# A change to a kernel

A Trainium2 kernel in Tile. Each change is traced through the code before it is run; then its result is given, and at the end why.

## The inputs

From the reference program:

~~~python
D_MODEL = 2048
BATCH = 1
SEQ = 256
DEPTH = 2
N_A_LAYERS = DEPTH // 2
N_B_LAYERS = DEPTH - N_A_LAYERS
GM_WIDTH = 2 * D_MODEL
GM_GROUPS = 16
GM_GROUP_DIM = GM_WIDTH // GM_GROUPS
CHUNK = 128
N_HEADS = 16
QK_NOPE_DIM = 128
QK_ROPE_DIM = 64
V_HEAD_DIM = 128
Q_LORA_RANK = 512
KV_LORA_RANK = 512
ATTN_WIDTH = N_HEADS * V_HEAD_DIM
ROPE_THETA = 10000.0
Q_BLOCK = 128
EPS = 1e-6
kernel_name = "yoco_gmlp_mla_adaln_trunk"
_drawn_inputs = setup_inputs
def setup_inputs(seed: int = 0) -> dict:
    key = jax.random.key(seed)
    ks = iter(jax.random.split(key, 32))
    D = D_MODEL
    def nrm(shape, std):
        return std * jax.random.normal(next(ks), shape, jnp.float32)
    return {
        "x": nrm((BATCH, SEQ, D), 1.0),
        "c": nrm((BATCH, D), 1.0),
        "ada_w": nrm((DEPTH, D, 3 * D), 0.5 * D ** -0.5),
        "ada_b": nrm((DEPTH, 3 * D), 0.02),
        "norm_g": 1.0 + nrm((DEPTH, D), 0.02),
        "a_w_in": nrm((N_A_LAYERS, D, 3 * GM_WIDTH), D ** -0.5),
        "a_ln_g": 1.0 + nrm((N_A_LAYERS, GM_WIDTH), 0.02),
        "a_ln_b": nrm((N_A_LAYERS, GM_WIDTH), 0.02),
        "a_w_s": nrm((N_A_LAYERS, GM_GROUPS, CHUNK, CHUNK), CHUNK ** -0.5),
        "a_b_s": 1.0 + nrm((N_A_LAYERS, GM_GROUPS, CHUNK), 0.1),
        "a_w_out": nrm((N_A_LAYERS, GM_WIDTH, D), GM_WIDTH ** -0.5),
        "kv_ada_w": nrm((D, 2 * D), 0.5 * D ** -0.5),
        "kv_ada_b": nrm((2 * D,), 0.02),
        "kv_norm_g": 1.0 + nrm((D,), 0.02),
        "kv_w_dkv": nrm((D, KV_LORA_RANK + QK_ROPE_DIM), D ** -0.5),
        "kv_g_kva": 1.0 + nrm((KV_LORA_RANK,), 0.02),
        "kv_w_ukv": nrm((KV_LORA_RANK, N_HEADS * (QK_NOPE_DIM + V_HEAD_DIM)), KV_LORA_RANK ** -0.5),
        "kv_g_kn": 1.0 + nrm((QK_NOPE_DIM,), 0.02),
        "kv_g_kr": 1.0 + nrm((QK_ROPE_DIM,), 0.02),
        "b_w_in": nrm((N_B_LAYERS, D, Q_LORA_RANK + ATTN_WIDTH), D ** -0.5),
        "b_g_qa": 1.0 + nrm((N_B_LAYERS, Q_LORA_RANK), 0.02),
        "b_w_uq": nrm((N_B_LAYERS, Q_LORA_RANK, N_HEADS * (QK_NOPE_DIM + QK_ROPE_DIM)), Q_LORA_RANK ** -0.5),
        "b_g_qn": 1.0 + nrm((N_B_LAYERS, QK_NOPE_DIM), 0.02),
        "b_g_qr": 1.0 + nrm((N_B_LAYERS, QK_ROPE_DIM), 0.02),
        "b_w_out": nrm((N_B_LAYERS, ATTN_WIDTH, D), ATTN_WIDTH ** -0.5),
    }
def setup_inputs(seed=0):
    import zlib
    import numpy as np
    out = dict(_drawn_inputs(seed))
    spreads = {}
    factors = {'ada_b': 3.776,
     'norm_g': 8.0,
     'a_ln_g': 8.0,
     'a_ln_b': 8.0,
     'a_b_s': 3.811,
     'kv_ada_b': 8.0,
     'kv_norm_g': 8.0,
     'kv_g_kva': 22.108,
     'kv_g_kn': 24.571,
     'kv_g_kr': 31.771,
     'b_g_qa': 8.0,
     'b_g_qn': 26.149,
     'b_g_qr': 34.051}
    for name, (base, spread) in spreads.items():
        noise = np.random.default_rng([zlib.crc32(name.encode()), seed]).standard_normal(out[name].shape)
        drawn = base * np.exp(spread * noise) if base else spread * noise
        out[name] = __import__('jax').numpy.asarray(drawn.astype(out[name].dtype))
    for name, factor in factors.items():
        out[name] = (out[name] * factor).astype(out[name].dtype)
    return out
~~~

## The kernel

This version passes the check below.

~~~python
from collections import deque
from contextlib import ExitStack, nullcontext
import concourse.bass as bass
import concourse.tile as tile
from concourse import mybir
from concourse._compat import with_exitstack
from concourse.masks import make_identity
F32 = mybir.dt.float32
F32R = mybir.dt.float32r
AF = mybir.ActivationFunctionType
ALU = mybir.AluOpType
AX = mybir.AxisListType
PSUM = bass.MemoryType.PSUM
P = 128
D = 2048
S = 256
NT = S // P
GW = 2 * D
GROUPS = 16
DN = 128
DR = 64
DV = 128
R = 512
EPS = 1e-6
KD = D // P
NB = 1024
NEG = -3.0e38
VEC_COLS = ["norm_g0", "norm_g1", "kv_norm_g", "kva", "qa", "gqn", "gkn", "bs", "bsh0", "bsc0", "bga0", "bsh1", "bsc1", "bga1", "bshk", "bsck"]
VEC_W = [KD, KD, KD, R // P, R // P, 1, 1, GROUPS] + 8 * [KD]
DQ = DN + DR
SCALE = float(DQ) ** -0.5
STAGES = (1, 1, 2, 2, 2)
TAIL = 1
AQ = 0.8
BQ = 0.7
EARLY = 4
MM = 4
BANKS = ({"mb": 2, "aux": 2}, {"mb": 1, "aux": 3}, {"tr": 1, "aux": 3})
SCRATCH = {"a": 4, "b": 4, "pair": 4, "h": 2, "sq": 2, "rm": 2}
LEAD = 2
STOP = 12
START = 3
CQ = 1.0
FQ = 0.5
QLEAD = 1
class Banks:
    def __init__(self, tc):
        self.tc, self.phase, self.ctx = tc, -1, ExitStack()
        self.mm = self.ctx.enter_context(tc.tile_pool(name="psm", bufs=MM, space=PSUM))
        self.sub = ExitStack()
        self.next()
    def next(self):
        self.sub.close()
        self.phase += 1
        self.n = -1
        self.split = BANKS[self.phase]
        self.pool = self.sub.enter_context(self.tc.tile_pool(name=f"ps{self.phase}", bufs=1, space=PSUM))
    def close(self):
        self.sub.close()
        self.ctx.close()
    def tile(self, tag, name):
        if tag == "mm":
            self.n += 1
            if self.n % (MM + self.split.get("mb", 0)) < MM:
                return self.mm.tile([P, 512], F32, tag=tag, name=name)
            tag = "mb"
        tag = tag if tag in self.split else "aux"
        return self.pool.tile([P, 512], F32, tag=tag, name=name, bufs=self.split[tag])
@with_exitstack
def trunk_kernel(ctx: ExitStack, tc: tile.TileContext, a: dict, out: bass.AP):
    nc = tc.nc
    ctx.enter_context(tc.manual_schedule(engines={nc.sync.engine}))
    const = ctx.enter_context(tc.tile_pool(name="const", bufs=1))
    big = ctx.enter_context(tc.tile_pool(name="big", bufs=13))
    wraw = ctx.enter_context(tc.tile_pool(name="wraw", bufs=4))
    wsp = ctx.enter_context(tc.tile_pool(name="wsp", bufs=4))
    tmp = ctx.enter_context(tc.tile_pool(name="tmp", bufs=2))
    sml = ctx.enter_context(tc.tile_pool(name="sml", bufs=4))
    banks = Banks(tc)
    ctx.callback(banks.close)
    def slot(name, dtype=F32):
        return big.tile([P, 2048], dtype, tag="big", name=name)
    def scratch(shape, name, tag="a", dtype=F32):
        return tmp.tile(shape, dtype, tag=tag, name=name, bufs=SCRATCH[tag])
    def bank(name, tag="aux"):
        return banks.tile(tag, name)
    crow = slot("crow")
    nc.sync.dma_start(crow[0:1, :], a["c"])
    xt = []
    for t in range(NT):
        x_sb = slot(f"x{t}")
        nc.sync.dma_start(x_sb, a["x"][t * P:(t + 1) * P, :])
        xt.append(x_sb)
    vec = const.tile([P, sum(VEC_W)], F32, name="vec")
    nc.sync.dma_start(vec, a["vecs"])
    col, o = {}, 0
    for n, w in zip(VEC_COLS, VEC_W):
        col[n] = vec[:, o:o + w]
        o += w
    s_b = slot("s_b")
    nc.scalar.activation(crow[0:1, :], crow[0:1, :], AF.Silu)
    nc.gpsimd.partition_broadcast(s_b, crow[0:1, :])
    ident = const.tile([P, P], F32, name="ident")
    make_identity(nc, ident)
    ones = const.tile([P, P], F32, name="ones")
    nc.vector.memset(ones, 1.0)
    nhalf = const.tile([P, 4], F32, name="nhalf")
    nc.vector.memset(nhalf, -0.5)
    def rstd_of(ms, n, scale=1.0):
        t = sml.tile([P, 4], F32, tag="rs0", name="rs0")
        r = sml.tile([P, 4], F32, tag="rs1", name="rs1")
        nc.vector.tensor_scalar(out=t[:, :n], in0=ms, scalar1=scale, scalar2=EPS, op0=ALU.mult, op1=ALU.add)
        nc.gpsimd.tensor_tensor(out=r[:, :n], in0=t[:, :n], in1=nhalf[:, :n], op=ALU.pow)
        return r[:, :n]
    def squares(dst, src, tag="sq"):
        j = scratch([P, src.shape[-1]], "sq", tag)
        nc.scalar.activation(j, src, AF.Square, accum_out=dst)
    def rms_rstd(pieces):
        n = len(pieces)
        ss = sml.tile([P, 4], F32, tag="ss4", name="ss4")
        for i, p in enumerate(pieces):
            squares(ss[:, i:i + 1], p, "a")
        return rstd_sum(ss, n, sum(p.shape[-1] for p in pieces))
    def rstd_sum(ss, n, width):
        if n > 1:
            sq = sml.tile([P, 1], F32, tag="ss1", name="ss1")
            nc.vector.tensor_reduce(out=sq, in_=ss[:, :n], axis=AX.X, op=ALU.add)
        else:
            sq = ss[:, 0:1]
        return rstd_of(sq, 1, 1.0 / width)
    def split(src, hi, lo):
        nc.scalar.copy(hi, src)
        nc.vector.tensor_tensor(out=lo, in0=src, in1=hi.bitcast(F32), op=ALU.subtract)
    hold = [None]
    class Ada:
        def __init__(self, name, w, c0):
            self.w, self.c0, self.k, self.name = w, c0, 0, name
            self.col = const.tile([P, KD], F32, name="col_" + name)
        def step(self):
            k, n = self.k, self.name
            r0 = self.c0 + k * P
            t = wraw.tile([P, D], F32, tag="raw", name="araw")
            nc.sync.dma_start(t, self.w[r0:r0 + P, :])
            o = self.col[:, k:k + 1]
            with tc.issue_after(hold[0].ins) if hold[0] else nullcontext():
                nc.vector.tensor_tensor_reduce(out=t, in0=t, in1=s_b, scale=1.0, scalar=col["b" + n][:, k:k + 1], op0=ALU.mult, op1=ALU.add, accum_out=o)
            if n.startswith("sc"):
                g = col[{"sc0": "norm_g0", "sc1": "norm_g1", "sck": "kv_norm_g"}[n]][:, k:k + 1]
                nc.vector.scalar_tensor_tensor(out=o, in0=o, scalar=1.0, in1=g, op0=ALU.add, op1=ALU.mult)
            self.k += 1
    ada_w, kvw = a["ada_wT"], a["kv_ada_wT"]
    ada = {
        "sh0": Ada("sh0", ada_w[0], 0), "sc0": Ada("sc0", ada_w[0], D), "ga0": Ada("ga0", ada_w[0], 2 * D),
        "sh1": Ada("sh1", ada_w[1], 0), "sc1": Ada("sc1", ada_w[1], D), "ga1": Ada("ga1", ada_w[1], 2 * D),
        "shk": Ada("shk", kvw, 0), "sck": Ada("sck", kvw, D),
    }
    background = [n for k in range(KD) for n in ("ga0",)] + [n for k in range(KD) for n in ("sh1", "sc1")] + \
                 [n for k in range(KD) for n in ("shk", "sck")] + [n for k in range(KD) for n in ("ga1",)]
    quota = [0.0]
    def bg(amount):
        quota[0] += amount
        while quota[0] >= 1.0 and background:
            quota[0] -= 1.0
            ada[background.pop(0)].step()
    def bg_until(left):
        while len(background) > left:
            ada[background.pop(0)].step()
    def gate_rows(n):
        g = slot("gate")
        for i in range(4):
            p = bank("px")
            for j in range(4):
                d = scratch([P, P], "diag", "rm")
                k = i * 4 + j
                nc.scalar.activation(d, ident, AF.Identity, scale=ada[n].col[:, k:k + 1])
                nc.tensor.matmul(p[:, j * P:(j + 1) * P], lhsT=ones, rhs=d, start=True, stop=True)
            nc.scalar.copy(g[:, i * 512:(i + 1) * 512], p)
        return g
    class Norm:
        def __init__(self, xt, name):
            self.xt = xt
            self.ts = [slot(f"{name}T{i}") for i in range(2)]
            self.st = [sml.tile([P, 4], F32, tag="st4", name="st4") for _ in range(NT)]
            self.rb = const.tile([P, S], F32, name=name + "rb")
        def chunk(self, t, q):
            src = self.xt[t][:, q * 512:(q + 1) * 512]
            squares(self.st[t][:, q:q + 1], src, "a")
            p = bank("px")
            for j in range(4):
                nc.tensor.transpose(p[:, j * P:(j + 1) * P], src[:, j * P:(j + 1) * P], ident)
            dst = self.ts[q // 2].rearrange("p (k t) -> p k t", t=S)[:, (q % 2) * 4:(q % 2) * 4 + 4, t * P:(t + 1) * P]
            nc.scalar.copy(dst, p.rearrange("p (k t) -> p k t", t=P))
        def finish(self, t):
            r = rstd_sum(self.st[t], 4, D)
            d = scratch([P, P], "diag", "rm")
            nc.vector.tensor_scalar_mul(d, ident, r)
            p = bank("px")
            nc.tensor.matmul(p[:, :P], lhsT=ones, rhs=d, start=True, stop=True)
            nc.scalar.copy(self.rb[:, t * P:(t + 1) * P], p[:, :P])
        def h(self, n, k, hi, lo, t0=0, t1=S):
            src = self.ts[k // 8][:, (k % 8) * S + t0:(k % 8) * S + t1]
            h = scratch([P, S], "h", "h")[:, :t1 - t0]
            b = ada["sh" + n].col[:, k:k + 1]
            nc.vector.scalar_tensor_tensor(out=h, in0=src, scalar=ada["sc" + n].col[:, k:k + 1], in1=self.rb[:, t0:t1], op0=ALU.mult, op1=ALU.mult)
            nc.scalar.activation(hi, h, AF.Identity, bias=b)
            return nc.vector.scalar_tensor_tensor(out=lo, in0=h, scalar=b, in1=hi.bitcast(F32), op0=ALU.add, op1=ALU.subtract)
    def small_pair():
        return [scratch([P, 2, S], g, "pair", F32R) for g in ("shi", "slo")]
    class H:
        def __init__(self, name):
            self.s = [[slot(f"{name}{'hl'[w]}{i}", F32R) for i in range(2)] for w in range(2)]
        def at(self, w, k):
            return self.s[w][k // 8][:, (k % 8) * S:(k % 8 + 1) * S]
        def lhs(self, kk):
            return lambda c, w: self.at(w, 2 * kk + c)
    def load_split(w, kk, n, nk=2):
        raw = wraw.tile([P, nk, n], F32, tag="raw", name="raw")
        nc.sync.dma_start(raw, w[kk * nk * P:(kk + 1) * nk * P, :].rearrange("(c p) n -> p c n", p=P))
        per = max(1, NB // n) if n < NB else 1
        parts = []
        for c0 in range(0, nk, per):
            hi = wsp.tile([P, per, n], F32R, tag="hi", name="hi")
            lo = wsp.tile([P, per, n], F32R, tag="lo", name="lo")
            split(raw[:, c0:c0 + per, :], hi, lo)
            parts += [(hi[:, c, :], lo[:, c, :]) for c in range(per)]
        return parts
    def mms(ps, t, lh, wt, widths, first, last):
        for c, (hi, lo) in enumerate(wt):
            for which, rhss in ((0, (hi, lo)), (1, (hi,))):
                lt = lh(c, which)[:, t * P:(t + 1) * P]
                for rhs in rhss:
                    off = 0
                    for i, wd in enumerate(widths):
                        nc.tensor.matmul(ps[i][:, :wd], lhsT=lt, rhs=rhs[:, off:off + wd],
                                         start=(first and c == 0 and which == 0 and rhs is hi),
                                         stop=(last and c == len(wt) - 1 and which == 1))
                        off += wd
    later = deque()
    def drive(items):
        items = iter(items)
        nxt = next(items, None)
        ready = nxt[0]() if nxt else None
        while nxt:
            cur, got = nxt, ready
            nxt = next(items, None)
            late = len(cur) > 3
            if nxt and not late:
                ready = nxt[0]()
            cur[1](got)
            if nxt and late:
                ready = nxt[0]()
            cur[2]()
            if later:
                later.popleft()()
    class Block:
        def __init__(self, lhs, w, nkk, widths, evac):
            self.lhs, self.w, self.nkk, self.widths, self.evac = lhs, w, nkk, widths, evac
            self.n = sum(widths)
            self.ps = None
            self.first = None
        def prepare(self, kk):
            return lambda: (load_split(self.w, kk, self.n), self.lhs(kk))
        def compute(self, kk, last=False):
            def f(got):
                fresh = self.ps is None
                if fresh:
                    if self.first:
                        self.first()
                    self.ps = [[bank("pm", "mm") for _ in self.widths] for _ in range(NT)]
                for t in range(NT):
                    mms(self.ps[t], t, got[1], got[0], self.widths, fresh, last or kk == self.nkk - 1)
            return f
        def close(self, evac=None, t=None):
            for t_ in range(NT) if t is None else (t,):
                for i, wd in enumerate(self.widths):
                    (evac or self.evac)(t_, i, self.ps[t_][i][:, :wd])
            if t is None:
                self.ps = None
        def items(self, quota=0.0, tail=0, after=None, before=None, then=None, start=0, stop=99):
            n = self.nkk - tail
            for kk in range(n):
                def post(kk=kk):
                    if kk == self.nkk - 1:
                        self.close()
                    if start <= kk < stop:
                        bg(quota)
                yield self.prepare(kk), self.compute(kk), post
            if tail:
                kks = range(n, self.nkk)
                def prep():
                    got = [self.prepare(kk)() for kk in kks]
                    if before:
                        before()
                    return got
                def comp(got):
                    for t in range(NT):
                        for j, kk in enumerate(kks):
                            mms(self.ps[t], t, got[j][1], got[j][0], self.widths, False, kk == self.nkk - 1)
                        self.close(t=t)
                        if after:
                            after(t)
                def post():
                    if then:
                        then()
                    bg(quota * tail if n < stop else 0.0)
                yield (prep, comp, post, "late") if then else (prep, comp, post)
    norm0 = Norm(xt, "x")
    for t in range(NT):
        for q in range(4):
            norm0.chunk(t, q)
        norm0.finish(t)
    h0 = H("h")
    w_in = a["a_w_in"]
    vt = [slot(f"v{i}").rearrange("p (t n) -> p t n", t=NT) for i in range(4)]
    sz = [None] * 4
    ut = slot("u0").rearrange("p (t n) -> p t n", t=NT)
    vst = const.tile([P, NT, 8, 6], F32, name="vst")
    def piece(tl, t, n):
        return tl[:, t, n * 512:(n + 1) * 512]
    def ev_v(i, t, n, ps):
        dst = piece(vt[i], t, n)
        nc.scalar.activation(dst, ps, AF.Gelu_apprx_tanh)
        nc.vector.bn_stats(vst[:, t, i * 2 + n, :], dst)
    def ev_z(i, t, n, ps):
        nc.scalar.activation(piece(sz[i], t, n), ps, AF.Silu)
    def uz(i, t, n, ps):
        u = scratch([P, 512], "ug")
        nc.scalar.activation(u, ps, AF.Gelu_apprx_tanh)
        y = piece(sz[i], t, n)
        nc.vector.tensor_tensor(out=y, in0=y, in1=u, op=ALU.mult)
    def in_block(which, i, evac):
        c0 = {"u": 0, "v": GW, "z": 2 * GW}[which] + i * NB
        return Block(h0.lhs, w_in[:, c0:c0 + NB], KD // 2, [512, 512], evac)
    sz[0] = slot("sz0").rearrange("p (t n) -> p t n", t=NT)
    blocks = [[in_block("v", i, None), vt[i], lambda t, n, ps, i=i: ev_v(i, t, n, ps)] for i in range(4)]
    blocks.append([in_block("z", 0, None), sz[0], lambda t, n, ps: ev_z(0, t, n, ps)])
    blocks.append([in_block("u", 0, None), ut, lambda t, n, ps: uz(0, t, n, ps)])
    def modulate(k):
        ada["sh0"].step()
        ada["sc0"].step()
        norm0.h("0", k, h0.at(0, k), h0.at(1, k))
    spilled = set()
    def spill(b, part):
        seen = b in spilled
        spilled.add(b)
        def ev(t, n, ps):
            p = piece(part, t, n)
            if seen:
                nc.vector.tensor_tensor(out=p, in0=ps, in1=p, op=ALU.add)
            else:
                nc.scalar.copy(p, ps)
        b.close(ev)
    def settle(b, part, fin):
        def ev(t, n, ps):
            p = piece(part, t, n)
            nc.vector.tensor_tensor(out=p, in0=ps, in1=p, op=ALU.add)
            fin(t, n, p)
        b.close(ev)
    def startup():
        order, kk0 = blocks if len(STAGES) % 2 else blocks[::-1], 0
        for s, width in enumerate(STAGES):
            final = s == len(STAGES) - 1
            ahead = [] if final else list(range(2 * (kk0 + width), 2 * (kk0 + width + STAGES[s + 1])))
            n, total, given = 0, width * len(order), 0
            for bi, (b, part, fin) in enumerate(order):
                stay = not final and bi == len(order) - 1
                for j in range(width):
                    n += 1
                    want = min(len(ahead), -(-len(ahead) * (n + LEAD) // total))
                    ks, given = ahead[given:want], max(given, want)
                    def post(b=b, part=part, fin=fin, end=j == width - 1, stay=stay, final=final, ks=ks):
                        if end and final:
                            settle(b, part, fin)
                        elif end and not stay:
                            spill(b, part)
                        if final:
                            bg(FQ)
                        for k in ks:
                            modulate(k)
                    yield b.prepare(kk0 + j), b.compute(kk0 + j, last=not stay and j == width - 1), post
            order = order[::-1]
            kk0 += width
    for k in range(2 * STAGES[0]):
        modulate(k)
    wsh = {}
    def spatial_weights():
        w = slot("wsT")
        nc.sync.dma_start(w, a["wsT"])
        wsh["T"] = w.rearrange("p (g t) -> p g t", t=P)
        nc.gpsimd.affine_select(out=wsh["T"], in_=wsh["T"], pattern=[[0, GROUPS], [1, P]], compare_op=ALU.is_ge, fill=0.0, base=0, channel_multiplier=-1)
        for t in range(NT):
            mv = sml.tile([P, 2], F32, tag="vmv", name="vmv")
            nc.vector.bn_aggr(mv, vst[:, t].rearrange("p a b -> p (a b)"))
            vr.append((mv, rstd_of(mv[:, 1:2], 1)))
    vr = []
    def ln_v(i, n):
        gb = []
        for w in ("a_ln_g", "a_ln_b"):
            row = scratch([1, 512], "lnrow", "b")
            c0 = i * NB + n * 512
            nc.sync.dma_start(row, a[w][:, c0:c0 + 512])
            g = scratch([P, 512], "lnb", "b")
            nc.gpsimd.partition_broadcast(g, row)
            gb.append(g)
        for t in range(NT):
            v = piece(vt[i], t, n)
            nc.vector.scalar_tensor_tensor(out=v, in0=v, scalar=vr[t][0][:, 0:1], in1=gb[0], op0=ALU.subtract, op1=ALU.mult)
            nc.vector.scalar_tensor_tensor(out=v, in0=v, scalar=vr[t][1], in1=gb[1], op0=ALU.mult, op1=ALU.add)
    yT = [None] * 4
    def mix(i, t, n):
        if yT[i] is None:
            yT[i] = slot(f"yT{i}").rearrange("p (f t) -> p f t", t=S)
        y = piece(sz[i], t, n)
        pmix = bank("pmix")
        for j in range(2):
            g = i * 4 + n * 2 + j
            nc.tensor.matmul(pmix[:, j * 256:(j + 1) * 256], lhsT=wsh["T"][:, g, :], rhs=piece(vt[i], t, n)[:, j * 256:(j + 1) * 256], start=True, stop=True)
        for j in range(2):
            g = i * 4 + n * 2 + j
            sl = slice(j * 256, (j + 1) * 256)
            nc.vector.scalar_tensor_tensor(out=y[:, sl], in0=pmix[:, sl], scalar=col["bs"][:, g:g + 1], in1=y[:, sl], op0=ALU.add, op1=ALU.mult)
        pt = bank("pt")
        for j in range(4):
            nc.tensor.transpose(pt[:, j * P:(j + 1) * P], y[:, j * P:(j + 1) * P], ident)
        nc.scalar.copy(yT[i][:, n * 4:n * 4 + 4, t * P:(t + 1) * P], pt.rearrange("p (f t) -> p f t", t=P))
    def rest_of_block(i):
        for n in range(2):
            later.append(lambda n=n: ln_v(i, n))
        for n in range(2):
            for t in range(NT):
                later.append(lambda n=n, t=t: mix(i, t, n))
    def gmlp():
        yield from startup()
        spatial_weights()
        attention_constants()
        rest_of_block(0)
        for i in range(1, 4):
            sz[i] = slot(f"sz{i}").rearrange("p (t n) -> p t n", t=NT)
            b = in_block("z", i, lambda t, n, ps, i=i: ev_z(i, t, n, ps))
            if i == 1:
                b.first = banks.next
            yield from b.items(AQ)
            yield from in_block("u", i, lambda t, n, ps, i=i: uz(i, t, n, ps)).items(AQ)
            rest_of_block(i)
        yield from project()
    def lhs_split(src2):
        def f(kk):
            hi, lo = small_pair()
            split(src2(kk), hi, lo)
            return lambda c, w: (hi, lo)[w][:, c, :]
        return f
    x1 = [slot(f"x1_{t}") for t in range(NT)]
    def residual(dst, x, c0, ps, gate):
        nc.vector.tensor_tensor(out=dst, in0=ps, in1=gate[:, c0:c0 + 512], op=ALU.mult)
        nc.vector.tensor_tensor(out=dst, in0=dst, in1=x, op=ALU.add)
    norm1 = Norm(x1, "z")
    gate0 = []
    def project():
        for i in range(2):
            xr = {}
            def ev_o(t, n, ps, i=i, xr=xr):
                c0 = i * NB + n * 512
                if not gate0:
                    gate0.append(gate_rows("ga0"))
                residual(x1[t][:, c0:c0 + 512], xr[t, n], c0, ps, gate0[0])
                norm1.chunk(t, 2 * i + n)
            def fetch(i=i, xr=xr):
                for t in range(NT):
                    for n in range(2):
                        c0 = i * NB + n * 512
                        xr[t, n] = scratch([P, 512], "xr", "b")
                        nc.sync.dma_start(xr[t, n], a["x"][t * P:(t + 1) * P, c0:c0 + 512])
            b = Block(lhs_split(lambda kk: yT[kk // 4][:, (kk % 4) * 2:(kk % 4) * 2 + 2, :]), a["a_w_out"][:, i * NB:(i + 1) * NB], GW // P // 2, [512, 512], ev_o)
            yield from b.items(AQ, tail=TAIL, after=early1 if i else None, then=late1 if i else None, before=fetch, stop=STOP if i else 99)
    at = {}
    def attention_constants():
        cs = scratch([P, NT, DR], "cs", "h")
        nc.sync.dma_start(cs, a["rope"])
        gr = scratch([P, 2, DR], "gr", "h")
        nc.sync.dma_start(gr, a["g_rope"].partition_broadcast(P))
        rc = const.tile([P, 2, NT, DR], F32, name="rc")
        rs = const.tile([P, 2, NT, DR], F32, name="rs")
        mask = const.tile([P, S], F32, name="mask")
        gqk = const.tile([P, 1], F32, name="gqk")
        nc.gpsimd.memset(mask, 0.0)
        nc.gpsimd.affine_select(out=mask[:, P:], in_=mask[:, P:], pattern=[[-1, P]], compare_op=ALU.is_ge, fill=NEG, base=0, channel_multiplier=1)
        for w in range(2):
            for t in range(NT):
                for h in range(2):
                    sl = slice(h * 32, (h + 1) * 32)
                    nc.gpsimd.tensor_tensor(out=rc[:, w, t, sl], in0=cs[:, t, 0:32], in1=gr[:, w, sl], op=ALU.mult)
                    nc.gpsimd.tensor_tensor(out=rs[:, w, t, sl], in0=cs[:, t, 32:64], in1=gr[:, w, sl], op=ALU.mult)
        nc.gpsimd.tensor_tensor(out=gqk, in0=col["gqn"], in1=col["gkn"], op=ALU.mult)
        at.update(rc=rc, rs=rs, mask=mask, gqk=gqk)
    def rope(dst, src, w, t, nh):
        c = at["rc"][:, w, t:t + 1, :].broadcast_to([P, nh, DR])
        s = at["rs"][:, w, t:t + 1, :].broadcast_to([P, nh, DR])
        m = scratch([P, nh, DR], "rm", "rm")
        nc.vector.tensor_tensor(out=m, in0=src, in1=s, op=ALU.mult)
        nc.vector.tensor_tensor(out=dst, in0=src, in1=c, op=ALU.mult)
        nc.vector.tensor_tensor(out=dst[:, :, 0:32], in0=dst[:, :, 0:32], in1=m[:, :, 32:64], op=ALU.subtract)
        nc.vector.tensor_tensor(out=dst[:, :, 32:64], in0=dst[:, :, 32:64], in1=m[:, :, 0:32], op=ALU.add)
    rinv = const.tile([P, NT, 16], F32, name="rinv")
    krT = const.tile([P, S], F32, name="krT")
    lat, szb, yb, gate1 = {}, {}, {}, {}
    w_b = a["b_w_in"]
    def early1(t):
        norm1.finish(t)
        if "h" not in at:
            at["h"] = H("g")
        h1 = at["h"]
        for k in range(EARLY):
            hold[0] = norm1.h("1", k, h1.at(0, k)[:, t * P:(t + 1) * P], h1.at(1, k)[:, t * P:(t + 1) * P], t * P, (t + 1) * P)
    def late1():
        h1 = at["h"]
        for k in range(EARLY, KD):
            norm1.h("1", k, h1.at(0, k), h1.at(1, k))
    def lhs_h1(kk):
        return lambda c, w: at["h"].at(w, 2 * kk + c)
    def latent(which, t, pieces, gname):
        r = rms_rstd(pieces)
        cn = scratch([P, R], "cn")
        o = 0
        for p in pieces:
            n = p.shape[-1]
            nc.scalar.activation(cn[:, o:o + n], p, AF.Identity, scale=r)
            o += n
        p = bank("px", "tr")
        for j in range(4):
            nc.tensor.transpose(p[:, j * P:(j + 1) * P], cn[:, j * P:(j + 1) * P], ident)
        if which not in lat:
            lat[which] = slot("lat" + which, F32R).rearrange("p (w k t) -> p w k t", w=2, t=S)
        lt = lat[which]
        h = scratch([P, 4, P], "hl")
        for j in range(4):
            nc.vector.tensor_scalar_mul(h[:, j, :], p[:, j * P:(j + 1) * P], col[gname][:, j:j + 1])
        split(h, lt[:, 0, :, t * P:(t + 1) * P], lt[:, 1, :, t * P:(t + 1) * P])
    def z_block(i):
        def ev(t, n, ps):
            if i not in szb:
                szb[i] = slot(f"szb{i}").rearrange("p (t n) -> p t n", t=NT)
            nc.scalar.activation(piece(szb[i], t, n), ps, AF.Silu)
        return Block(lhs_h1, w_b[:, R + i * NB:R + (i + 1) * NB], KD // 2, [512, 512], ev)
    def lhs_k(kk):
        while ada["sck"].k < 2 * kk + 2:
            ada[background.pop(0)].step()
        hi, lo = small_pair()
        for c in range(2):
            norm1.h("k", 2 * kk + c, hi[:, c, :], lo[:, c, :])
        return lambda c, w: (hi, lo)[w][:, c, :]
    half = {}
    def ev_dkv(t, n, ps):
        if n == 0:
            half[t] = ps
            return
        w = R - 288
        latent("kv", t, [half[t], ps[:, 0:w]], "kva")
        kr = ps[:, w:w + DR]
        r = rms_rstd([kr])
        kn = scratch([P, 1, DR], "kn")
        nc.scalar.activation(kn[:, 0, :], kr, AF.Identity, scale=r)
        kd = scratch([P, 2, DR], "kd")
        rope(kd[:, 0:1, :], kn, 1, t, 1)
        nc.vector.tensor_copy(kd[:, 1, :], kd[:, 0, :])
        p = bank("px", "tr")
        nc.tensor.transpose(p[:, :P], kd.rearrange("p a b -> p (a b)"), ident)
        hold[0] = nc.vector.tensor_copy(krT[:, t * P:(t + 1) * P], p[:, :P])
    def lhs_lat(which):
        return lambda c, w: lat[which][:, w, c, :]
    pairs = [None] * 8
    def head_rstd(ss, scale, n):
        t = sml.tile([P, 4], F32, tag="hms", name="hms")
        r = sml.tile([P, 4], F32, tag="hr", name="rs1")
        o = 0
        for w in scale:
            nc.vector.tensor_scalar(out=t[:, o:o + 2], in0=ss[:, o:o + 2], scalar1=1.0 / w, scalar2=EPS, op0=ALU.mult, op1=ALU.add)
            o += 2
        nc.gpsimd.tensor_tensor(out=r[:, :n], in0=t[:, :n], in1=nhalf[:, :n], op=ALU.pow)
        return r
    def keys(i):
        def prep():
            return load_split(a["kv_w_ukv"][:, i * 512:(i + 1) * 512], 0, 512, 4)
        def comp(wt):
            pairs[i]["pk"] = [bank("pk", "mm") for _ in range(NT)]
            for t in range(NT):
                mms([pairs[i]["pk"][t]], t, lhs_lat("kv"), wt, [512], True, True)
        def post():
            kT, vv = pairs[i]["kT"], pairs[i]["vv"]
            for t in range(NT):
                pv = pairs[i]["pk"][t].rearrange("p (h d) -> p h d", d=DN + DV)
                ss = sml.tile([P, 2], F32, tag="ss", name="ssk")
                for j in range(2):
                    squares(ss[:, j:j + 1], pv[:, j, 0:DN])
                nc.vector.tensor_copy(vv[:, t, :, :], pv[:, :, DN:])
                rn = head_rstd(ss, [DN], 2)
                kt = scratch([P, 2, DN], "kt")
                p = bank("px", "tr")
                for j in range(2):
                    nc.scalar.activation(kt[:, j, :], pv[:, j, 0:DN], AF.Identity, scale=rn[:, j:j + 1])
                    nc.tensor.transpose(p[:, j * P:(j + 1) * P], kt[:, j, :], ident)
                nc.scalar.copy(kT[:, :, t * P:(t + 1) * P], p[:, :2 * P].rearrange("p (h s) -> p h s", s=P))
            later.append(lambda: attend(2 * i))
            later.append(lambda: attend(2 * i + 1))
            bg(CQ)
        return prep, comp, post
    def queries(i):
        def prep():
            return load_split(a["b_w_uq"][:, i * 2 * DQ:(i + 1) * 2 * DQ], 0, 2 * DQ, 4)
        def comp(wt):
            s = slot("pair")
            pairs[i] = dict(kT=s[:, 0:512].rearrange("p (h s) -> p h s", s=S), vv=s[:, 512:1024].rearrange("p (t h d) -> p t h d", t=NT, d=DV),
                            qT=s[:, 1024:1536].rearrange("p (h s) -> p h s", s=S), qrT=s[:, 1536:1792])
            pairs[i]["pq"] = [bank("pq", "mm") for _ in range(NT)]
            for t in range(NT):
                mms([pairs[i]["pq"][t]], t, lhs_lat("q"), wt, [2 * DQ], True, True)
        def post():
            qT, qrT = pairs[i]["qT"], pairs[i]["qrT"]
            for t in range(NT):
                pv = pairs[i]["pq"][t][:, :2 * DQ].rearrange("p (h d) -> p h d", d=DQ)
                ss = sml.tile([P, 4], F32, tag="ssq", name="ssq")
                for j in range(2):
                    squares(ss[:, j:j + 1], pv[:, j, 0:DN])
                    squares(ss[:, 2 + j:3 + j], pv[:, j, DN:])
                rn = head_rstd(ss, [DN, DR], 4)
                qt = scratch([P, 2, DQ], "qt")
                for j in range(2):
                    nc.scalar.activation(qt[:, j, 0:DN], pv[:, j, 0:DN], AF.Identity, scale=rn[:, j:j + 1])
                    nc.scalar.activation(qt[:, j, DN:], pv[:, j, DN:], AF.Identity, scale=rn[:, 2 + j:3 + j])
                qro = scratch([P, 2, DR], "qro")
                rope(qro, qt[:, :, DN:], 0, t, 2)
                p = bank("px", "tr")
                for j in range(2):
                    nc.tensor.transpose(p[:, j * P:(j + 1) * P], qt[:, j, 0:DN], ident)
                nc.tensor.transpose(p[:, 2 * P:3 * P], qro.rearrange("p a b -> p (a b)"), ident)
                nc.scalar.activation(qT[:, :, t * P:(t + 1) * P], p[:, :2 * P].rearrange("p (h s) -> p h s", s=P), AF.Identity, scale=at["gqk"])
                nc.vector.tensor_copy(qrT[:, t * P:(t + 1) * P], p[:, 2 * P:3 * P])
            bg(CQ)
        return prep, comp, post
    TQ = ((0, P), (P, P + S))
    def attend(h):
        i, j = divmod(h, 2)
        kT, vv, qT, qrT = (pairs[i][n] for n in ("kT", "vv", "qT", "qrT"))
        pS = bank("pS")
        pb = j * DR
        for t, (c0, c1) in enumerate(TQ):
            nk = c1 - c0
            nc.tensor.matmul(pS[:, c0:c1], lhsT=qT[:, j, t * P:(t + 1) * P], rhs=kT[:, j, 0:nk], start=True, stop=False)
            nc.tensor.matmul(pS[:, c0:c1], lhsT=qrT[pb:pb + DR, t * P:(t + 1) * P], rhs=krT[pb:pb + DR, 0:nk], start=False, stop=True)
        pr = scratch([P, P + S], "pr", "b")
        mx = sml.tile([P, 4], F32, tag="mx", name="mx")
        for t, (c0, c1) in enumerate(TQ):
            nc.vector.tensor_tensor_reduce(out=pr[:, c0:c1], in0=pS[:, c0:c1], in1=at["mask"][:, S - (c1 - c0):], scale=1.0, scalar=-3.4e38, op0=ALU.add, op1=ALU.max, accum_out=mx[:, t:t + 1])
        nc.vector.tensor_scalar_mul(mx[:, 2:4], mx[:, 0:2], -SCALE)
        sm = sml.tile([P, NT], F32, tag="sm", name="sm")
        for t, (c0, c1) in enumerate(TQ):
            nc.scalar.activation(pr[:, c0:c1], pr[:, c0:c1], AF.Exp, bias=mx[:, 2 + t:3 + t], scale=SCALE, accum_out=sm[:, t:t + 1])
        nc.vector.reciprocal(rinv[:, :, h], sm)
        pT = bank("pT")
        pO = (pT[:, P + S:], pS[:, P + S:])
        for b in range(3):
            nc.tensor.transpose(pT[:, b * P:(b + 1) * P], pr[:, b * P:(b + 1) * P], ident)
        pts = scratch([P, P + S], "pts", "b")
        nc.vector.tensor_copy(pts, pT[:, :P + S])
        nc.tensor.matmul(pO[0], lhsT=pts[:, 0:P], rhs=vv[:, 0, j, :], start=True, stop=True)
        nc.tensor.matmul(pO[1], lhsT=pts[:, P:2 * P], rhs=vv[:, 0, j, :], start=True, stop=False)
        nc.tensor.matmul(pO[1], lhsT=pts[:, 2 * P:3 * P], rhs=vv[:, 1, j, :], start=False, stop=True)
        for t in range(NT):
            y = szb[h // 8][:, t, (h % 8) * DV:(h % 8 + 1) * DV]
            nc.vector.scalar_tensor_tensor(out=y, in0=pO[t], scalar=rinv[:, t, h:h + 1], in1=y, op0=ALU.mult, op1=ALU.mult)
        if j == 0:
            return
        if i // 4 not in yb:
            yb[i // 4] = slot(f"yb{i // 4}").rearrange("p (f t) -> p f t", t=S)
        p = bank("px")
        for jj in range(2):
            for t in range(NT):
                hh = (2 * i + jj) % 8
                nc.tensor.transpose(p[:, jj * S + t * P:jj * S + (t + 1) * P], szb[i // 4][:, t, hh * DV:(hh + 1) * DV], ident)
        nc.scalar.copy(yb[i // 4][:, (i % 4) * 2:(i % 4) * 2 + 2, :], p.rearrange("p (j t) -> p j t", t=S))
    def ev_out(t, n, ps, i):
        c0 = i * NB + n * 512
        if 0 not in gate1:
            gate1[0] = gate_rows("ga1")
        r = scratch([P, 512], "res")
        residual(r, x1[t][:, c0:c0 + 512], c0, ps, gate1[0])
        nc.scalar.dma_start(out[t * P:(t + 1) * P, c0:c0 + 512], r)
    def attention():
        yield from z_block(0).items(BQ, start=START)
        yield from Block(lhs_h1, w_b[:, 0:R], KD // 2, [512], lambda t, n, ps: latent("q", t, [ps], "qa")).items(BQ)
        b = z_block(1)
        b.first = banks.next
        yield from b.items(BQ)
        yield from Block(lhs_k, a["kv_w_dkv"], KD // 2, [288, 288], ev_dkv).items()
        for i in range(8 + QLEAD):
            if i < 8:
                yield queries(i)
            if i >= QLEAD:
                yield keys(i - QLEAD)
        for i in range(2):
            b = Block(lhs_split(lambda kk: yb[kk // 4][:, (kk % 4) * 2:(kk % 4) * 2 + 2, :]), a["b_w_out"][:, i * NB:(i + 1) * NB], KD // 2, [512, 512], lambda t, n, ps, i=i: ev_out(t, n, ps, i))
            yield from b.items(0.0, tail=TAIL if i else 0)
    def everything():
        yield from gmlp()
        yield from attention()
    drive(everything())
def _inputs(inp):
    import numpy as np
    def cols(v):
        return np.asarray(v).reshape(-1, P).T
    f = {k: np.asarray(v) for k, v in inp.items()}
    arrays = {
        "x": f["x"][0], "c": f["c"], "ada_wT": f["ada_w"].transpose(0, 2, 1), "a_w_in": f["a_w_in"][0],
        "a_ln_g": f["a_ln_g"], "a_ln_b": f["a_ln_b"], "a_w_out": f["a_w_out"][0],
        "kv_ada_wT": f["kv_ada_w"].T, "kv_w_dkv": f["kv_w_dkv"],
        "kv_w_ukv": f["kv_w_ukv"], "b_w_in": f["b_w_in"][0], "b_w_uq": f["b_w_uq"][0], "b_w_out": f["b_w_out"][0],
        "wsT": f["a_w_s"][0].transpose(2, 0, 1).reshape(P, GROUPS * P),
        "vecs": np.concatenate([cols(f["norm_g"][0]), cols(f["norm_g"][1]), cols(f["kv_norm_g"]),
                                cols(f["kv_g_kva"]), cols(f["b_g_qa"][0]), cols(f["b_g_qn"][0]), cols(f["kv_g_kn"]),
                                f["a_b_s"][0].T] + [cols(f["ada_b"][i, j * D:(j + 1) * D]) for i in range(2) for j in range(3)]
                               + [cols(f["kv_ada_b"][j * D:(j + 1) * D]) for j in range(2)], axis=1),
        "g_rope": np.stack([f["b_g_qr"][0], f["kv_g_kr"]])[None],
    }
    pos = np.arange(S, dtype=np.float32)
    inv = (np.float32(10000.0) ** (-np.arange(0, DR, 2, dtype=np.float32) / np.float32(DR))).astype(np.float32)
    ang = pos[:, None] * inv[None, :]
    arrays["rope"] = np.concatenate([np.cos(ang), np.sin(ang)], axis=1).astype(np.float32).reshape(NT, P, DR).transpose(1, 0, 2)
    return {k: np.ascontiguousarray(v) for k, v in arrays.items()}
def kernel(**inputs):
    import concourse.bacc as _bacc
    from concourse.bass_utils import run_bass_kernel_spmd as _run
    arrays = _inputs(inputs)
    nc = _bacc.Bacc("TRN2", target_bir_lowering=False, num_devices=1)
    aps = {k: nc.dram_tensor(f"in_{k}", v.shape, mybir.dt.from_np(v.dtype), kind="ExternalInput").ap() for k, v in arrays.items()}
    out = nc.dram_tensor("out_0", (S, D), F32, kind="ExternalOutput").ap()
    with tile.TileContext(nc, schedule_with_timeline_sim=True) as tc:
        trunk_kernel(tc, aps, out)
    r = _run(nc, [{f"in_{k}": v for k, v in arrays.items()}], core_ids=[0])
    return r.results[0]["out_0"].reshape(1, S, D)
~~~

## The check

Each version is built for the chip and then run in the instruction-level simulator with its race detector on. The run must end, and the outputs must be finite and agree with the reference within bounds. A version can fail by a data race, a semaphore race, a deadlock, NaN or inf, wrong values, a read of memory that it has not written, or a refusal by the build. The simulator fills memory that was never written with NaN and refuses most reads of bytes that still belong to an earlier tile. Tile gives a tile its slot at its first write; tiles of one tag take their slots in the order in which the code first writes them, while other ready work may be reordered; a deadlock over slots is found when the kernel is built.

## Change 1, to the kernel above

~~~diff
--- before.py
+++ after.py
@@ -34,8 +34,7 @@
 AQ = 0.8
 BQ = 0.7
 EARLY = 4
-MM = 4
-BANKS = ({"mb": 2, "aux": 2}, {"mb": 1, "aux": 3}, {"tr": 1, "aux": 3})
+BANKS = ({"mb": 2, "aux": 2}, {"mb": 1, "aux": 3}, {"mb": 1, "tr": 1, "aux": 2})
 SCRATCH = {"a": 4, "b": 4, "pair": 4, "h": 2, "sq": 2, "rm": 2}
 LEAD = 2
 STOP = 12
@@ -43,10 +42,11 @@
 CQ = 1.0
 FQ = 0.5
 QLEAD = 1
+WIDE = 2
 class Banks:
     def __init__(self, tc):
         self.tc, self.phase, self.ctx = tc, -1, ExitStack()
-        self.mm = self.ctx.enter_context(tc.tile_pool(name="psm", bufs=MM, space=PSUM))
+        self.mm = self.ctx.enter_context(tc.tile_pool(name="psm", bufs=2, space=PSUM))
         self.sub = ExitStack()
         self.next()
     def next(self):
@@ -54,6 +54,7 @@
         self.phase += 1
         self.n = -1
         self.split = BANKS[self.phase]
+        self.turn = 2 * ["ma"] + (2 * ["mc"] if self.phase < len(BANKS) - 1 else []) + self.split.get("mb", 0) * ["mb"]
         self.pool = self.sub.enter_context(self.tc.tile_pool(name=f"ps{self.phase}", bufs=1, space=PSUM))
     def close(self):
         self.sub.close()
@@ -61,9 +62,9 @@
     def tile(self, tag, name):
         if tag == "mm":
             self.n += 1
-            if self.n % (MM + self.split.get("mb", 0)) < MM:
-                return self.mm.tile([P, 512], F32, tag=tag, name=name)
-            tag = "mb"
+            tag = self.turn[self.n % len(self.turn)]
+        if tag in ("ma", "mc"):
+            return self.mm.tile([P, 512], F32, tag=tag, name=name)
         tag = tag if tag in self.split else "aux"
         return self.pool.tile([P, 512], F32, tag=tag, name=name, bufs=self.split[tag])
 @with_exitstack
@@ -253,7 +254,8 @@
             if later:
                 later.popleft()()
     class Block:
-        def __init__(self, lhs, w, nkk, widths, evac):
+        def __init__(self, lhs, w, nkk, widths, evac, tag="mm"):
+            self.tag = tag
             self.lhs, self.w, self.nkk, self.widths, self.evac = lhs, w, nkk, widths, evac
             self.n = sum(widths)
             self.ps = None
@@ -266,7 +268,7 @@
                 if fresh:
                     if self.first:
                         self.first()
-                    self.ps = [[bank("pm", "mm") for _ in self.widths] for _ in range(NT)]
+                    self.ps = [[bank("pm", self.tag) for _ in self.widths] for _ in range(NT)]
                 for t in range(NT):
                     mms(self.ps[t], t, got[1], got[0], self.widths, fresh, last or kk == self.nkk - 1)
             return f
@@ -525,7 +527,7 @@
             n = p.shape[-1]
             nc.scalar.activation(cn[:, o:o + n], p, AF.Identity, scale=r)
             o += n
-        p = bank("px", "tr")
+        p = bank("px")
         for j in range(4):
             nc.tensor.transpose(p[:, j * P:(j + 1) * P], cn[:, j * P:(j + 1) * P], ident)
         if which not in lat:
@@ -535,12 +537,13 @@
         for j in range(4):
             nc.vector.tensor_scalar_mul(h[:, j, :], p[:, j * P:(j + 1) * P], col[gname][:, j:j + 1])
         split(h, lt[:, 0, :, t * P:(t + 1) * P], lt[:, 1, :, t * P:(t + 1) * P])
-    def z_block(i):
+    def z_block(i, lo=0, hi=2, tag="mm"):
         def ev(t, n, ps):
             if i not in szb:
                 szb[i] = slot(f"szb{i}").rearrange("p (t n) -> p t n", t=NT)
-            nc.scalar.activation(piece(szb[i], t, n), ps, AF.Silu)
-        return Block(lhs_h1, w_b[:, R + i * NB:R + (i + 1) * NB], KD // 2, [512, 512], ev)
+            nc.scalar.activation(piece(szb[i], t, lo + n), ps, AF.Silu)
+        c0 = R + i * NB
+        return Block(lhs_h1, w_b[:, c0 + lo * 512:c0 + hi * 512], KD // 2, (hi - lo) * [512], ev, tag)
     def lhs_k(kk):
         while ada["sck"].k < 2 * kk + 2:
             ada[background.pop(0)].step()
@@ -562,7 +565,7 @@
         kd = scratch([P, 2, DR], "kd")
         rope(kd[:, 0:1, :], kn, 1, t, 1)
         nc.vector.tensor_copy(kd[:, 1, :], kd[:, 0, :])
-        p = bank("px", "tr")
+        p = bank("px")
         nc.tensor.transpose(p[:, :P], kd.rearrange("p a b -> p (a b)"), ident)
         hold[0] = nc.vector.tensor_copy(krT[:, t * P:(t + 1) * P], p[:, :P])
     def lhs_lat(which):
@@ -677,28 +680,35 @@
                 hh = (2 * i + jj) % 8
                 nc.tensor.transpose(p[:, jj * S + t * P:jj * S + (t + 1) * P], szb[i // 4][:, t, hh * DV:(hh + 1) * DV], ident)
         nc.scalar.copy(yb[i // 4][:, (i % 4) * 2:(i % 4) * 2 + 2, :], p.rearrange("p (j t) -> p j t", t=S))
-    def ev_out(t, n, ps, i):
-        c0 = i * NB + n * 512
-        if 0 not in gate1:
-            gate1[0] = gate_rows("ga1")
-        r = scratch([P, 512], "res")
-        residual(r, x1[t][:, c0:c0 + 512], c0, ps, gate1[0])
-        nc.scalar.dma_start(out[t * P:(t + 1) * P, c0:c0 + 512], r)
+    def out_block(lo, hi, tag="mm"):
+        def ev(t, n, ps):
+            c0 = (lo + n) * 512
+            if 0 not in gate1:
+                gate1[0] = gate_rows("ga1")
+            r = scratch([P, 512], "res")
+            residual(r, x1[t][:, c0:c0 + 512], c0, ps, gate1[0])
+            nc.scalar.dma_start(out[t * P:(t + 1) * P, c0:c0 + 512], r)
+        return Block(lhs_split(lambda kk: yb[kk // 4][:, (kk % 4) * 2:(kk % 4) * 2 + 2, :]), a["b_w_out"][:, lo * 512:hi * 512], KD // 2, (hi - lo) * [512], ev, tag)
     def attention():
         yield from z_block(0).items(BQ, start=START)
-        yield from Block(lhs_h1, w_b[:, 0:R], KD // 2, [512], lambda t, n, ps: latent("q", t, [ps], "qa")).items(BQ)
-        b = z_block(1)
+        b = Block(lhs_k, a["kv_w_dkv"], KD // 2, [288, 288], ev_dkv)
+        yield from b.items()
+        b = Block(lhs_h1, w_b[:, 0:R], KD // 2, [512], lambda t, n, ps: latent("q", t, [ps], "qa"))
         b.first = banks.next
-        yield from b.items(BQ)
-        yield from Block(lhs_k, a["kv_w_dkv"], KD // 2, [288, 288], ev_dkv).items()
-        for i in range(8 + QLEAD):
-            if i < 8:
-                yield queries(i)
-            if i >= QLEAD:
-                yield keys(i - QLEAD)
-        for i in range(2):
-            b = Block(lhs_split(lambda kk: yb[kk // 4][:, (kk % 4) * 2:(kk % 4) * 2 + 2, :]), a["b_w_out"][:, i * NB:(i + 1) * NB], KD // 2, [512, 512], lambda t, n, ps, i=i: ev_out(t, n, ps, i))
-            yield from b.items(0.0, tail=TAIL if i else 0)
+        yield from b.items(CQ)
+        fill = [z_block(1, n, n + 1, "mc").items() for n in range(2)]
+        w0 = out_block(0, 1, "mc").items()
+        fill = [f for z in fill for f in z]
+        heads = [f(i + d) for i in range(-QLEAD, 8) for f, d in ((queries, QLEAD), (keys, 0)) if 0 <= i + d < 8]
+        for i, hd in enumerate(heads):
+            for _ in range(WIDE):
+                if fill:
+                    yield fill.pop(0)
+            yield hd
+        yield from fill
+        yield from w0
+        yield from out_block(1, 2).items()
+        yield from out_block(2, 4).items(0.0, tail=TAIL)
     def everything():
         yield from gmlp()
         yield from attention()
~~~

### Trace

1. The hunks in order.
- Constants: `MM` goes. Phase 2 of `BANKS` becomes `{"mb": 1, "tr": 1, "aux": 2}`. `WIDE = 2` is new.
- `Banks.__init__`: pool `psm` has `bufs=2`, now with two tags, `ma` and `mc`.
- `Banks.next`: builds the list `self.turn`.
- `Banks.tile`: an `mm` request takes its tag from `turn`. `ma` and `mc` go to `psm`, the rest to the phase pool.
- `Block`: gains `tag`, used when `self.ps` is allocated.
- `latent` and `ev_dkv`: their transposes move from `tr` to `aux`.
- `z_block`: gains `lo, hi, tag`. Weight columns and `piece` index shift by `lo`.
- `out_block` replaces `ev_out`.
- `attention`: new order z0, dkv, q (with `banks.next`), then heads mixed with two half-blocks of z1 on `mc`, then three out blocks covering columns 0:1, 1:2 and 2:4 in units of 512.

2. PSUM total. Each tile is one 2 KiB bank, and the Trainium skill gives 8 banks per partition. `psm` holds 2 `ma` + 2 `mc` = 4. Phase 0 adds 2+2, phase 1 adds 1+3, phase 2 adds 1+1+2. Every phase makes 8, so space is not refused.

3. Rotation in phases 0 and 1. With phase 0, `self.phase < len(BANKS) - 1` is `0 < 2`, so `turn` is ma, ma, mc, mc, mb, mb. Phase 1 gives ma, ma, mc, mc, mb. The old code gave four `mm` and then the `mb` ones, so the period and the slot reused at each position match: 6 and 5 banks against 4 held by one block. This part closes.

4. Is `banks.next` at the q block safe? It runs in that block's first `compute`. `drive` has by then run `cur[2]()` of dkv item kk=7, whose `post` calls `self.close()`, so `half[t]` and the second piece are read in code order before the phase pool closes. `lat` and krT use `bank("px")` = `aux`, present in phase 1 with 3 slots. This closes.

5. Background supply. Before z0, the quota given is 12·0.5 + 48·0.8 + 16·0.8 + 12·0.8 = 66.8, so 66 steps; z0 adds 5·0.7, making 70 of 96. The list holds 16 ga0, 32 sh1/sc1, 32 shk/sck, 16 ga1. `lhs_k` pops until `ada["sck"].k` reaches `2 * kk + 2`, ending at 80 steps, and shk is always popped before sck. The q block gives 8·`CQ` = 8 more, and the 16 heads give 16, so all of ga1 is done before `gate_rows("ga1")`. This closes.

6. Head order and `fill`. `heads` is q0, q1, k0, q2, k1, q3, k2, q4, k3, … k7: 16 entries. `fill` has 2·8 = 16 items, two before each head, so the last comes just before q4. `szb[1]` is first read by `attend(8)`, appended by k4's post, after fill is used up. The comprehension runs the `items` generators eagerly, but they yield only closures with `kk=kk` bound, so nothing is emitted early. Both halves write `piece(szb[1], t, lo + n)` with lo = 0 and 1. All columns are covered.

7. Reads of `yb` by the out blocks. k7's post appends attends 14 and 15; the first pop follows at k7 and the second after the first w0 item. `prepare(4)` is the first that uses `yb[1]`, and it is called during w0's fourth item. The tiles are therefore written, in code order, before that read. Column offsets `(lo + n) * 512` match the weight slices 0:512, 512:1024 and 1024:2048. This closes.

8. Weight tiles at 512 columns: `per = NB // 512` = 2, so one hi and one lo tile of [P, 2, 512] per kk, the same bytes as a [P, 1, 1024] pair doubled. This is the size that `load_split` already makes for the n=512 q block. It closes.

9. Slots of `mc` in phase 2. z1 half 0 holds `NT * 1` = 2 of 2, closes at its kk=7, then half 1 and w0 follow the same way. Nothing else asks for `mc` in phase 2. This closes.

10. Slots of `mm` in phase 2. Now `self.phase < len(BANKS) - 1` is `2 < 2`, false, so `turn` is `["ma", "ma", "mb"]`: three banks in all. Requests count from `self.n = -1`: q block 2 (n 0–1), heads 16·2 = 32 (n 2–33), `out_block(1, 2)` 2 (n 34–35). Each of these holds two at a time, which three banks can serve.

11. What does `out_block(2, 4)` ask for? Its tag is the default `mm`, widths are 2·[512], and `self.ps = [[bank("pm", self.tag) for _ in self.widths] for _ in range(NT)]` makes 4 tiles at n = 36, 37, 38, 39. 36 % 3 = 0, so the tags are ma, ma, mb, ma. The fourth tile, (t=1, i=1), needs a third `ma` slot of two, and must wait for the release of (t=0, i=0).

12. Could (t=0, i=0) be released first? Its last reader is `self.close(t=t)` for t=0 in the tail item, after kk=7's matmuls on t=0. Those need kk = 1…7 weights and lhs. Could the scheduler run t=0's matmuls ahead while t=1, i=1 waits? At 1024 columns `per` = 1, so each kk takes two `hi` and two `lo` tiles out of `bufs=4`: room for two kk. The `pair` tag also has 4 slots, two per kk. The kk=0 tiles are read by the matmuls of (t=1, i=1), so they are not released, and kk=2 cannot be split into `hi` and `lo`. t=0 cannot reach kk=7. The cycle is: fourth tile → release of the first → kk=2 weights → release of kk=0 weights → matmul into the fourth tile. No reordering breaks it. The unused `mc` slots do not help, because a tag has its own slots.

13. Big slots, also in doubt. Around q2, `x1` (2), `h1` (4), `szb[0]`, two `lat`, `s_b`, pair 1, `yb[0]` and `szb[1]` are 13 of 13. Pair 2 then waits on pair 1, `s_b` or `h1`, while its evacuation may hold the one `tr` bank that k1 needs to finish pair 1. Whether other ready work frees a slot first is not settled here; a failure there would be of the same kind.

14. Weighing. Addresses, writers and column indices close. The out block of four banks over a three-bank rotation fails on every schedule, and a deadlock over slots is found when the kernel is built, so no simulated value comes first. The forecast is a deadlock at `out_block(2, 4)`, or at the big slots before it.

Verdict before the run: it deadlocks (chance of passing: 3 in 100).

### Result

The version deadlocked.

~~~text
DeadlockException: Deadlock detected!
Tile hi_9625 (needed by I-9627, InstTensorCopy from kernel.py::133) is waiting for a slot of tag 'hi' (without tag= or offset=, a tile's tag is its name) of pool 'wsp' (bufs=4); all of that tag's slots are held by hi_9549, hi_9553, hi_9583, hi_9587.
Tile pm_9598 (needed by I-9612, InstMatmult from kernel.py::235) is waiting for a slot of tag 'ma' of pool 'psm' (bufs=2); all of that tag's slots are held by pm_9595, pm_9596.
Tile raw_9775 (needed by I-9776, InstDMACopy from kernel.py::219) is waiting for a slot of tag 'raw' (without tag= or offset=, a tile's tag is its name) of pool 'wraw' (bufs=4); all of that tag's slots are held by raw_9623, raw_9661, raw_9699, raw_9737.
Tile shi_9633 (needed by I-9635, InstTensorCopy from kernel.py::133) is waiting for a slot of tag 'pair' of pool 'tmp' (bufs=4); all of that tag's slots are held by shi_9557, shi_9591, slo_9558, slo_9592.
If the tiles on a line above must be live at the same time, raise bufs= for their tag or give some of them another tag.
  line 745, in kernel: with tile.TileContext(nc, schedule_with_timeline_sim=True) as tc:
~~~

## Trying a fix

Steps 11 and 12 found it: pm_9598 is that fourth tile, waiting for tag 'ma' held by pm_9595 and pm_9596; 'hi', 'pair' and 'raw' waits follow behind it. The last block needs a four-bank rotation, and the two 'mc' banks are free after `w0`.

~~~diff
--- before.py
+++ after.py
@@ -709,4 +709,5 @@
         yield from w0
         yield from out_block(1, 2).items()
+        banks.turn = 2 * ["ma"] + 2 * ["mc"]
         yield from out_block(2, 4).items(0.0, tail=TAIL)
     def everything():
~~~

The new turn takes effect after `out_block(1, 2)` has its tiles, so n = 36 to 39 give ma, ma, mc, mc: two per tag, no PSUM added. `w0` and `out_block(1, 2)` need neither the new block's tiles nor its weights to finish. No 'big' or 'tr' tile stands in the message, which speaks against step 13's worry. What remains is a fault of values or races that the build hid. Chance of passing: 88 in 100.

The patched version passed the check.

The run confirms the four-bank rotation and the count for n = 36 to 39, and shows no fault of values or races; the patched version was not run on a chip. It cures the fault. Heads and half-blocks stay as the change set them. The last block gives up the `mb` bank, and its rotation is now set in `attention`, outside `Banks`. Putting `mc` into the expression for `turn` in `Banks.next` would not be the same mend: the heads would then draw `mc` tiles too, while a half-block of z1 holds both.

## Why change 1 failed

The rule is the stated slot rule: tiles of one tag share its `bufs` slots, and a tile past that number waits for a release under the same tag. Before the change all `mm` tiles in phase 2 drew on one tag with `MM = 4` slots, and that phase had no `mb`, so every four-tile block found four slots there.

On a chip. The build stops while the instructions are being ordered, so no program exists and nothing reaches a chip.

The trace in hindsight. Steps 10 to 12 decided it, and they hold.

Step 7 is false in "the first pop follows at k7": k6 and k7 are adjacent, so the pop at k7 runs `attend(13)`; 14 and 15 follow the first and second w0 items. `yb[1]` is still ready before `prepare(4)`.

Step 8 is false in "the same bytes as a [P, 1, 1024] pair doubled": 2·512 = 1024 columns, the same bytes undoubled.

Step 13 left the big slots open. The message lists no `big` wait, and the patched version builds with the same head order, so that doubt is settled and "or at the big slots before it" in step 14 falls away.

To carry over. When a change shortens a rotation of tile tags, count for each later block how many tiles of one tag it holds at once, starting from the running request number, and compare that with the tag's `bufs`. Past that number a tile waits, and the build deadlocks if the release it waits for itself depends on that tile; idle slots under another tag do not help.
